# A change to a kernel

A Trainium2 kernel in Tile. Each change is traced through the code before it is run; then its result is given, and at the end why.

## The inputs

From the reference program:

~~~python
D_MODEL = 1024
BATCH = 1
SEQ = 256
DEPTH = 1
N_ATTN_HEADS = 8
HEAD_DIM = 64
ATTN_WIDTH = N_ATTN_HEADS * HEAD_DIM
N_RG_BLOCKS = 8
RG_WIDTH = 512
RG_BLOCK = RG_WIDTH // N_RG_BLOCKS
MIX_WIDTH = ATTN_WIDTH + RG_WIDTH
IN_COLS = 3 * ATTN_WIDTH + 2 * RG_WIDTH
DILATED_PATTERNS = ((128, 1), (512, 4), (2048, 16))
BAND_BLOCK = 64
ROPE_THETA = 10000.0
CONV_WIDTH = 4
CONV_PAD_LEFT = 2
CONV_PAD_RIGHT = 1
RG_C = 8.0
N_MEM = 256
N_CROSS_HEADS = 4
CROSS_HEAD_DIM = 128
CROSS_WIDTH = N_CROSS_HEADS * CROSS_HEAD_DIM
D_FF = 4 * D_MODEL
NORM_EPS = 1e-6
NEG_BIG = -1e30
DEPTH_2 = 2
N_BRANCH = 4
BRANCH_WIDTH = 256
MLA_HEADS = 4
MLA_Q_LORA = 384
MLA_KV_LORA = 128
MLA_NOPE = 64
MLA_ROPE = 32
MLA_V = 64
FNET_GROUPS = 4
FNET_GROUP_DIM = 64
DIFF_HEADS = 4
DIFF_HEAD_DIM = 32
HGRN_HEADS = 4
HGRN_KEY_DIM = 64
HGRN_VAL_DIM = 64
HGRN_CHUNK = 64
D_FF_2 = -(-8 * D_MODEL // (3 * 256)) * 256
Q_BLOCK = 128
EPS = 1e-6
IN_TOTAL = sum(IN_WIDTHS)
_drawn_inputs = setup_inputs
def setup_inputs(seed=0):
    out = dict(first_inputs(seed))
    for name, value in second_inputs(seed + 1).items():
        if name != "x":
            out[name + "_2"] = value
    return out
def setup_inputs(seed=0):
    import zlib
    import numpy as np
    out = dict(_drawn_inputs(seed))
    spreads = {}
    factors = {'rg_a_b': 8.0,
     'rg_x_b': 8.0,
     'norm_cross_g': 8.0,
     'norm_mem_g': 4.862,
     'mla_g_qa_2': 8.0,
     'mla_g_kva_2': 8.0,
     'mla_g_qn_2': 8.0,
     'mla_g_kn_2': 8.0,
     'diff_g_qn_2': 8.0,
     'diff_g_kn_2': 8.0,
     'diff_lk2_2': 3.487,
     'diff_g_sub_2': 8.0,
     'hgrn_g_on_2': 7.758,
     'ln_ffn_2': 3.156}
    for name, (base, spread) in spreads.items():
        noise = np.random.default_rng([zlib.crc32(name.encode()), seed]).standard_normal(out[name].shape)
        drawn = base * np.exp(spread * noise) if base else spread * noise
        out[name] = jnp.asarray(drawn.astype(out[name].dtype))
    for name, factor in factors.items():
        out[name] = (out[name] * factor).astype(out[name].dtype)
    return out
~~~

## The kernel

This version passes the check below. Parts that the changes do not touch are left out, as marked.

~~~python
import math
from contextlib import ExitStack
import numpy as np
import concourse.bass as bass
import concourse.tile as tile
from concourse import mybir
F32 = mybir.dt.float32
F32R = mybir.dt.float32r
BF16 = mybir.dt.bfloat16
I32 = mybir.dt.int32
U8 = mybir.dt.uint8
AF = mybir.ActivationFunctionType
OP = mybir.AluOpType
AX = mybir.AxisListType.X
PSUM = bass.MemoryType.PSUM
T = 256
D = 1024
KD = D // 128
EPS = 1e-6
FF2 = 2816
TB = 8
LAYERS = 2
BRANCHES = (1, 0, 2, 3)
OUT_ORDER = (4, 5, 6, 7, 0, 1, 2, 3)
NL, NX = 3, 4
NW = 5
SB = 8
WARM = 36
G4, H2 = 16, 12
A0, A1 = 2, 4
X0, X1 = 1, 3
D0, D1 = 2, 4
M0, M1 = 1, 2
HA, HR, HM, HN = 200, 100, 100, 400
OFF = {}
_o = 0
for _n, _w in (("c_q", 384), ("c_kv", 128), ("k_rope", 32), ("fnet", 256), ("dq", 256), ("dk", 256),
               ("dv", 256), ("hq", 256), ("hi", 256), ("hff", 256), ("hfb", 256), ("hg", 256),
               ("gate", 4096)):
    OFF[_n] = (_o, _w)
    _o += _w
def _cols(name):
    o, w = OFF[name]
    return np.arange(o, o + w)
def _forget_cols():
    f, b = _cols("hff").reshape(4, 64), _cols("hfb").reshape(4, 64)
    return np.stack([f, b], 1).reshape(-1)
def _krope_cols():
    o, _ = OFF["k_rope"]
    t1, t2 = np.arange(o, o + 16), np.arange(o + 16, o + 32)
    return np.concatenate([t2, t1, t2, t1, t1, t2, t1, t2])
def plan():
    p = []
    r = np.arange
    def f(key, idx, cols, order=None):
        p.append((key, idx, cols, "F" if order is None else order))
    def t(key, idx, cols):
        p.append((key, idx, cols, "T"))
    t("w_in", (0,), 1536 + r(512))
    f("w_in", (0,), r(512))
    f("w_in", (0,), 512 + r(512))
    t("w_in", (0,), 1024 + r(512))
    f("w_in", (0,), 2048 + r(512))
    f("w_ck", (0,), r(512))
    f("w_out", (0,), r(1024), OUT_ORDER)
    f("w_cq", (0,), r(512))
    t("w_cv", (0,), r(512))
    f("w_co", (0,), r(1024))
    f("w_mlp_in", (0,), r(4096))
    f("w_mlp_out", (0,), r(1024))
    for l in range(LAYERS):
        f("w_in_2", (l,), _forget_cols())
        t("w_in_2", (l,), _cols("fnet"))
        for n in ("hq", "hg", "dq", "dk", "c_kv"):
            f("w_in_2", (l,), _cols(n))
        f("w_in_2", (l,), _krope_cols())
        f("w_in_2", (l,), _cols("c_q"))
        t("w_in_2", (l,), np.concatenate([_cols("hi"), _cols("dv")]))
        for n in BRANCHES:
            w = 1024 if n != BRANCHES[-1] else 256
            for o in range(0, 1024, w):
                f("w_in_2", (l,), _cols("gate")[n * 1024 + o:n * 1024 + o + w])
                f("w_branch_2", (l, n), o + r(w))
        f("w_out_2", (l,), r(1024))
        f("w_gate_up_2", (l,), np.concatenate(
            [np.concatenate([j * 128 + r(128), FF2 + j * 128 + r(128)]) for j in range(FF2 // 128)]))
        f("w_down_2", (l,), r(1024))
    return p
def stream_array(inp):
    tiles = []
    for key, idx, cols, kind in plan():
        w = np.asarray(inp[key])[idx][:, cols]
        k, n = w.shape
        w = w.reshape(k // 128, 128, n)
        if not isinstance(kind, str):
            w, kind = w[list(kind)], "F"
        if kind == "F":
            w = w.reshape(k // 128, 128, n // 128, 128).transpose(2, 0, 1, 3).reshape(-1, 128, 128)
        else:
            w = w.reshape(k // 128, 128, n // 128, 128).transpose(0, 2, 1, 3).reshape(-1, 128, 128)
        tiles.append(w)
    a = np.concatenate(tiles, axis=0)
    assert a.shape[0] % TB == 0, a.shape
    return np.ascontiguousarray(a.reshape(-1, TB, 128, 128).transpose(0, 2, 1, 3)).reshape(-1, 128, TB * 128)
class Cols:
    def __init__(self):
        self.at, self.parts, self.n = {}, [], 0
    def add(self, name, a):
        a = np.ascontiguousarray(a, dtype=np.float32).reshape(128, -1)
        self.at[name] = (self.n, a.shape[1])
        self.parts.append(a)
        self.n += a.shape[1]
    def array(self):
        return np.concatenate(self.parts, axis=1)
def fm(v):
    v = np.asarray(v)
    return np.moveaxis(v.reshape((v.shape[0] // 128, 128) + v.shape[1:]), 0, 1)
def rep(v, n):
    return np.tile(np.asarray(v), n)
def mla_rows(odd):
    plain = np.arange(64)
    a, b = 64 + np.arange(16), 80 + np.arange(16)
    return np.concatenate([a, b, b, a, plain] if odd else [plain, a, b, b, a])
def params(inp):
    c = Cols()
    for n in ("norm_mix_g", "norm_mem_g", "norm_cross_g", "norm_mlp_g"):
        c.add(n, fm(inp[n][0]))
    c.add("norm_final_g", fm(inp["norm_final_g"]))
    f32 = np.float32
    c.add("invf", np.tile((f32(10000.0) ** (-np.arange(32, dtype=f32) / f32(32))).astype(f32), 4))
    c.add("conv_w", fm(np.asarray(inp["conv_w"])[0].T))
    c.add("conv_b", fm(inp["conv_b"][0]))
    for n in ("rg_a_b", "rg_x_b", "rg_lambda"):
        c.add(n, fm(np.asarray(inp[n])[0].reshape(2, 512).T).transpose(0, 2, 1))
    for l in range(LAYERS):
        c.add(f"ln_mix{l}", fm(inp["ln_mix_2"][l]))
        c.add(f"ln_ffn{l}", fm(inp["ln_ffn_2"][l]))
        c.add(f"g_qa{l}", fm(inp["mla_g_qa_2"][l]))
        c.add(f"g_kva{l}", fm(inp["mla_g_kva_2"][l]))
        g = np.asarray(inp["mla_g_qn_2"][l])
        g = np.stack([g[mla_rows(0)], g[mla_rows(1)]], 1)
        c.add(f"mqg{l}", g)
        g = np.asarray(inp["mla_g_kn_2"][l])
        c.add(f"mkn{l}", np.concatenate([g[:64], g[:64]]))
        c.add(f"mkr{l}", np.concatenate([rep(np.concatenate([g[80:96], g[64:80]]), 2), rep(g[64:96], 2)]))
        for n, a in (("dgq", "diff_g_qn_2"), ("dgk", "diff_g_kn_2")):
# ... lines 147 to 154 left out
def small_weights(inp, l):
    uq = np.asarray(inp["mla_w_uq_2"][l])
    cols = np.concatenate([h * 96 + mla_rows(h % 2) for h in range(4)])
    uq = uq[:, cols].reshape(3, 128, 512).transpose(1, 0, 2).reshape(128, 1536)
    ukv = np.asarray(inp["mla_w_ukv_2"][l])
    kn = np.concatenate([h * 128 + np.arange(64) for h in range(4)])
    return np.concatenate([uq, ukv[:, kn], ukv[:, kn + 64]], axis=1)
def gate_blocks(inp):
    a = [np.asarray(inp[n])[0].reshape(2, 4, 2, 64, 64) for n in ("rg_a_w", "rg_x_w")]
    a = np.stack(a, 0)
    return np.ascontiguousarray(a.transpose(3, 4, 0, 1, 2, 5)).reshape(2, 64, 16, 64)
def constants():
# ... lines 167 to 169 left out
    c.add("sgn", np.tile(np.repeat([-1.0, 1.0], 32), 2))
    c.add("ssum", np.tile(np.eye(64), (2, 2)))
# ... lines 172 to 210 left out
def masks():
    s = np.arange(128)
    m = np.zeros((128, 7, 128))
    for li in range(7):
        b = 1 << li
        m[:, li] = (s[:, None] // (2 * b) == s[None] // (2 * b)) & (s[:, None] // b != s[None] // b)
    return m.reshape(128, 7 * 128).astype(np.uint8)
def bc(ap, shape):
    return ap.to_broadcast(shape)
class Kern:
    def __init__(self, ctx, tc, a, pcols, ccols, depth=5, ahead=2):
# ... lines 222 to 225 left out
        pool = lambda n, b, **k: ctx.enter_context(tc.tile_pool(name=n, bufs=b, **k))
# ... lines 227 to 248 left out
    def g4(self, name, dt=F32, shape=None):
        return self.gp.tile(shape or [128, 4, T], dt, name=name, tag="g4", bufs=G4)
    def small(self, name, n, dt=F32):
        return self.sp.tile([128, 16], dt, name=name, tag="small", bufs=24)[:, :n]
    def ps(self, name):
        return self.px.tile([128, 512], F32, name=name, tag="px")
    def pso(self, name):
        return self.po.tile([128, 512], F32, name=name, tag="po")
    def psl(self, name):
        return self.pl.tile([128, 512], F32, name=name, tag="pl")
    def C(self, name):
        o, n = self.cc.at[name]
        return self.ct[:, o:o + n]
    def G(self, name):
        o, n = self.pc.at[name]
        return self.pt[:, o:o + n]
    def _dma(self):
        if self.nd >= self.nblk:
            return
        w = self.wp.tile([128, TB * 128], F32, name="w", tag="w", bufs=NW)
# ... lines 269 to 278 left out
    def _split(self):
# ... lines 280 to 286 left out
        hi = self.wp.tile([128, SB * 128], F32R, name="whi", tag="whi", bufs=4)[:, :size * 128]
        lo = self.wp.tile([128, SB * 128], F32R, name="wlo", tag="wlo", bufs=4)[:, :size * 128]
# ... lines 289 to 292 left out
    def wtile(self, n=1):
        t0, size = self.parts[self.pi]
        while self.ns < min(self.pi + 1 + self.ahead, len(self.parts)):
            self._split()
        o = self.ti - t0
        assert o + n <= size
        hi, lo = self.blk_split[self.pi]
        self.ti += n
        if o + n == size:
            self.blk_split.pop(self.pi)
            self.pi += 1
        return hi[:, o * 128:(o + n) * 128], lo[:, o * 128:(o + n) * 128]
    def segment(self, key, idx, ncols, kind):
        assert self.plan[self.seg] == (key, idx, ncols, kind), (self.plan[self.seg], key, idx, ncols, kind)
        self.seg += 1
    def mm3(self, out, wh, wl, xh, xl, first, last, shared=False):
        mm = self.nc.tensor.matmul
        mm(out, wh, xh, start=first, stop=False, skip_group_check=shared)
        mm(out, wh, xl, start=False, stop=False, skip_group_check=shared)
        mm(out, wl, xh, start=False, stop=last, skip_group_check=shared)
    def split(self, hi, lo, src, scale=1.0):
        nc = self.nc
        nc.scalar.activation(hi, src, AF.Copy, scale=scale)
        if isinstance(scale, float) and scale == 1.0:
            nc.vector.tensor_tensor(lo, src, hi.bitcast(F32), op=OP.subtract)
        else:
            nc.vector.scalar_tensor_tensor(lo, src, scale, hi.bitcast(F32), op0=OP.mult, op1=OP.subtract)
    def rpow(self, name, src, n, mul, add):
        v = self.small("v", n)
        self.nc.vector.tensor_scalar(v, src, mul, add, op0=OP.mult, op1=OP.add)
        r = self.small(name, n)
        self.last_pow = self.nc.gpsimd.tensor_tensor(r, v, self.mhalf[:, :n], op=OP.pow)
        return r
    def bcast(self, r, cols, name):
        out = self.ps(name).rearrange("p (c t) -> p c t", t=T)
        for i, s in enumerate(cols):
            for h in range(2):
                x = r[:, h, s]
                n = x.shape[1]
                if n == 1:
                    src = x.to_broadcast([128, 128])
                else:
                    src = self.sp.tile([128, n, 128 // n], F32, name="rep", tag="rep", bufs=4)
                    self.nc.vector.tensor_copy(src, x.rearrange("p (n o) -> p n o", o=1)
                                               .to_broadcast([128, n, 128 // n]))
                    src = src.rearrange("p n o -> p (n o)")
                self.nc.tensor.transpose(out[:, i, h * 128:h * 128 + 128], src, self.C("ident"))
        return out
    def token_sums(self, ps, squares):
        for h in range(2):
            for i, (s, e) in enumerate(squares):
                self.nc.tensor.matmul(ps[:, h], s[:, h * 128:h * 128 + 128], e,
                                      start=(i == 0), stop=(i == len(squares) - 1))
class Norm:
    def __init__(self, K, n=KD, eng=None):
        self.K, self.n, self.k, self.filled = K, n, 0, 0
        self.eng = eng or K.nc.vector
        self.acc = None
    def square(self, src, scale=None):
        K = self.K
        n = src.shape[1]
        o = self.filled % 2
        if o == 0:
            self.sq = K.h2("sq")
        assert o + n <= 2
        if scale is None:
            K.nc.scalar.activation(self.sq[:, o:o + n], src, AF.Square)
        else:
            for c in range(n):
                K.nc.scalar.activation(self.sq[:, o + c], src[:, c], AF.Square, scale=scale[:, c:c + 1])
        self.filled += n
        if self.filled % 2 == 0:
            sq = self.sq
            K.defer(lambda: self.add(sq))
    def add(self, sq):
        K = self.K
        self.k += 2
        if self.acc is None:
            self.acc = sq
        else:
            self.eng.tensor_tensor(self.acc, self.acc, sq, op=OP.add)
        if self.k == self.n:
            a = self.acc
            self.eng.tensor_tensor(a[:, 0], a[:, 0], a[:, 1], op=OP.add)
    def sums(self):
        K = self.K
        assert self.k == self.n
        st = K.ps("ss")[:, :2]
        K.token_sums(st.rearrange("p (h n) -> p h n", h=2), [(self.acc[:, 0], K.C("ones")[:, :1])])
        return st
    def spread(self, r, name):
        K = self.K
        p = K.bcast(r.rearrange("p (h n) -> p h n", h=2), [slice(0, 1)], name + "p")
        b = K.sp.tile([128, T], F32, name=name + "b", tag="rb", bufs=3)
        K.nc.scalar.activation(b, p[:, 0, :], AF.Copy)
        return b
def run(gen):
    for _ in gen:
        pass
def interleave(filler, gens):
    gens = list(gens)
    fill = iter(filler)
    more = True
    while more or gens:
        if more:
            more = next(fill, StopIteration) is not StopIteration
        gens = [g for g in gens if next(g, StopIteration) is not StopIteration]
def advance(gens):
    return [g for g in gens if next(g, StopIteration) is not StopIteration]
def urgent(tc, gen, offset):
    while True:
        with tc.high_priority(offset):
            if next(gen, StopIteration) is StopIteration:
                return
        yield
class Body(Kern):
    def h2(self, name, dt=F32):
        return self.gp.tile([128, 2, T], dt, name=name, tag="h2", bufs=H2)
    def own(self, name, shape=None):
        return self.gp.tile(shape or [128, 2, T], F32, name=name, tag=name, bufs=1)
    def defer(self, f, n=1):
        while len(self.deferred) <= n:
            self.deferred.append([])
        self.deferred[n].append(f)
    def tick(self):
        if self.deferred:
            for f in self.deferred.pop(0):
                f()
    def boundary(self):
        self.tick()
        self.flush()
    def flush(self):
        p, self.pend = self.pend, []
        for f, a in p:
            f(*a)
    def lin(self, key, idx, M, act, consume, K=KD, fine=False, half=False, m0=0):
        self.segment(key, idx, M * 128, "F")
        for m in range(0, M, 2):
            n = min(2, M - m)
            ps = self.psl("pl").rearrange("p (c t) -> p c t", c=2)
            one = fine and m + 2 >= M
            for c in range(n):
                for k in range(K):
                    wh, wl = self.wtile()
                    xh, xl = act(k)
                    self.mm3(ps[:, c, :], wh, wl, xh, xl, k == 0, k == K - 1)
                self.tick()
                if c == n - 1 or one:
                    self.flush()
                if one:
                    consume(m0 + m + c, ps[:, c:c + 1], 1)
                if half and c < n - 1:
                    yield
            if n == 1:
                self.tick()
            if not one:
                self.pend.append((consume, (m0 + m, ps[:, :n], n)))
            yield
    def lin_w(self, key, idx, M, act, consume, K=KD, fine=False):
        self.segment(key, idx, M * 128, "F")
        mm = self.nc.tensor.matmul
        for m in range(0, M, 2):
            ps = self.pw.tile([128, 2, 2, T], F32, name="pw", tag="pw")
            one = fine and m + 2 >= M
            for c in range(2):
                for k in range(K):
                    wh, wl = self.wtile()
                    x = act(k)
                    mm(ps[:, c], wh, x, start=k == 0, stop=False, skip_group_check=True)
                    mm(ps[:, c, 0], wl, x[:, 0], start=False, stop=k == K - 1, skip_group_check=True)
                self.tick()
                if c == 1 or one:
                    self.flush()
                if one:
                    consume(m + c, ps[:, c:c + 1], 1)
            if not one:
                self.pend.append((consume, (m, ps, 2)))
            yield
    def joined(self, ps, n, name):
        t = self.h2(name)[:, :n]
        self.nc.scalar.activation(t, ps[:, :, 1], AF.Copy)
        self.nc.vector.tensor_tensor(t, ps[:, :, 0], t, op=OP.add)
        return t
    def lin_k(self, key, idx, M, act, consume, K=KD):
        self.segment(key, idx, M * 128, "T")
        ps = [self.ps("plk").rearrange("p (c t) -> p c t", c=2) for _ in range(M // 2)]
        for k in range(K):
            wh, wl = self.wtile(M)
            xh, xl = act(k)
            for c in range(M):
                s = slice(c * 128, c * 128 + 128)
                self.mm3(ps[c // 2][:, c % 2], wh[:, s], wl[:, s], xh, xl, k == 0 and c % 2 == 0, k == K - 1, True)
            if k >= K - 2:
                self.tick()
        for c in range(0, M, 2):
            self.pend.append((consume, (c, ps[c // 2], 2)))
        yield
    def lin_t(self, key, idx, ncols, act, consume, K=KD, steps=2):
        self.segment(key, idx, ncols, "T")
        ps = [self.psl("pl") for _ in range(2)]
        mm = self.nc.tensor.matmul
        for k in range(K):
            wh, wl = self.wtile(ncols // 128)
            xh, xl = act(k)
            for h in range(2):
                o = ps[h][:, :ncols]
                s = slice(h * 128, h * 128 + 128)
                mm(o, xh[:, s], wh, start=(k == 0), stop=False)
                mm(o, xh[:, s], wl, start=False, stop=False)
                mm(o, xl[:, s], wh, start=False, stop=(k == K - 1))
            if k % 2:
                self.boundary()
                if k < K - 1 and (k + 1) % (K // steps) == 0:
                    yield
        for h in range(2):
            consume(h, ps[h][:, :ncols])
        yield
    def drive(self, items):
        active = []
        for it in items:
            what, g = it if isinstance(it, tuple) else ("run", it)
            if what in ("start", "begin"):
                if what == "start":
                    self.flush()
                active.append(g)
            elif what == "need":
                self.flush()
                run(g)
            else:
                for _ in (g() if what == "lin" else g):
                    active = advance(active)
    def softmax(self, ps, scale, bias=None, normalize=True):
        nc = self.nc
        number = isinstance(scale, float)
        mx = self.small("mx", 2)
        src = ps
        if bias is not None:
            src = self.h2("sb")
            for q in range(2):
                nc.vector.tensor_tensor_reduce(src[:, q], ps[:, q], bias[:, q], 1.0, -3.0e38,
                                               OP.add, OP.max, mx[:, q:q + 1])
        else:
            nc.vector.tensor_reduce(mx, ps, AX, OP.max)
        nm = self.small("nm", 2)
        if number:
            nc.vector.tensor_scalar(nm, mx, -scale, None, op0=OP.mult)
        else:
            nc.vector.scalar_tensor_tensor(nm, mx, -1.0, scale, op0=OP.mult, op1=OP.mult)
        p = self.h2("p")
        den = self.small("den", 2)
        for q in range(2):
            nc.scalar.activation(p[:, q], src[:, q], AF.Exp, bias=nm[:, q:q + 1],
                                 scale=scale if number else scale[:, q:q + 1], accum_out=den[:, q:q + 1])
        rd = self.small("rd", 2)
        nc.vector.reciprocal(rd, den)
        if normalize:
            for q in range(2):
                nc.vector.tensor_scalar(p[:, q], p[:, q], rd[:, q:q + 1], None, op0=OP.mult)
        return p, rd
    def times(self, p, r):
        for q in range(2):
            self.nc.scalar.activation(p[:, q], p[:, q], AF.Copy, scale=r[:, q:q + 1])
    def transpose_p(self, p):
        pt = self.ps("ptp").rearrange("p (k t) -> p k t", k=2)
        for k in range(2):
            for q in range(2):
                self.nc.tensor.transpose(pt[:, k, q * 128:q * 128 + 128], p[:, q, k * 128:k * 128 + 128],
                                         self.C("ident"))
        s = self.h2("pts")
        self.nc.scalar.activation(s, pt, AF.Copy)
        return s
    def swap(self, src, n):
        s = self.h2("sw")
        for b in range(0, 128, n):
            o = b ^ n
            self.nc.sync.dma_start(s[o:o + n], src[b:b + n])
        return s
    def square(self, src, name="sq"):
        s = self.h2(name)
        self.nc.scalar.activation(s, src, AF.Square)
        return s
    def setup(self):
        nc, a, cst = self.nc, self.a, self.cst
        self.h = cst.tile([128, KD, T], F32, name="h")
        self.misc = cst.tile([128, 512], F32, name="misc")
        self.pt = cst.tile([128, a["P"].shape[1]], F32, name="pt")
        self.ct = cst.tile([128, a["C"].shape[1]], F32, name="ct")
        self.xx = cst.tile([128, KD, 2, T], F32R, name="xx")
        self.xh, self.xl = self.xx[:, :, 0], self.xx[:, :, 1]
        z = cst.tile([128, 128], BF16, name="warm")
# ... lines 583 to 598 left out
    def setup_late(self):
        nc, a, cst = self.nc, self.a, self.cst
        self.gb = [self.g4(f"gb{i}", shape=[128, 8, 128]) for i in range(2)]
        for i in range(2):
            nc.gpsimd.memset(self.gb[i], 0.0)
            for s in range(2):
                nc.sync.dma_start(self.gb[i][64 * s:64 * s + 64, :, 64 * s:64 * s + 64],
                                    a["gw"][s, :, 8 * i:8 * i + 8])
    def load_mem(self):
        self.mem = [self.g4(f"mem{i}") for i in range(2)]
        for i in range(2):
            self.nc.sync.dma_start(self.mem[i], self.a["memT"][:, 4 * i:4 * i + 4])
    def derived(self):
# ... lines 612 to 616 left out
        nc.vector.tensor_tensor(ab, t, lam, op=OP.max)
        one = self.misc[:, 16:24]
        nc.gpsimd.memset(one, math.e)
        nab = self.small("l2", 8)
        nc.vector.tensor_scalar(nab, ab, -1.0, None, op0=OP.mult)
        u = self.small("l3", 8)
        nc.gpsimd.tensor_tensor(u, one, nab, op=OP.pow)
        d = self.small("l4", 8)
        nc.vector.tensor_scalar(d, u, 2.0, None, op0=OP.add)
# ... lines 626 to 652 left out
    def rope_tables(self):
# ... lines 654 to 657 left out
        def new():
            n[0] += 1
            return buf[(n[0] - 1) // 16][:, (n[0] - 1) % 16]
        def ts(x, s1, s2, o0, o1):
            y = new()
            g.tensor_scalar(y, x, s1, s2, op0=o0, op1=o1)
            return y
        def tt(x, y, op):
            z = new()
            g.tensor_tensor(z, x, y, op=op)
            return z
        MAGIC = 12582912.0
        def rnd(x, s):
            return ts(ts(x, s, MAGIC, OP.mult, OP.add), -MAGIC, 1.0, OP.add, OP.mult)
        def mul(x, s):
            return ts(x, s, 0.0, OP.mult, OP.add)
        C = (6.283203125, -1.7818063497543335e-05, 2.430837753308879e-10)
# ... lines 675 to 684 left out
        def turns(k, parts):
            w = mul(k, parts[0])
            w = tt(w, rnd(w, 1.0), OP.subtract)
            w = tt(w, mul(k, parts[1]), OP.add)
            return tt(w, mul(k, parts[2]), OP.add)
# ... lines 690 to 707 left out
        self.rope = cst.tile([128, 2, T], F32, name="rope")
    def rope_spread(self):
# ... lines 710 to 713 left out
        sel = self.gp.tile([128, 4, 128], F32, name="sel", tag="h2", bufs=H2)
# ... lines 715 to 723 left out
    def prep(self, src, k0, norm, g, xh, xl, n):
        for k in range(k0, k0 + n):
            self.split(xh[:, k], xl[:, k], src[:, k], scale=g[:, k:k + 1])
        norm.square(src[:, k0:k0 + n])
    def act(self, xh, xl):
        return lambda k: (xh[:, k], xl[:, k])
    def norm_later(self, norm, name, at=2, width=D):
        out = {}
        def first():
            out["r"] = self.rpow(name + "r", norm.sums(), 2, 1.0 / width, EPS)
        def second():
            out["b"] = norm.spread(out["r"], name)
        def ahead(f):
            with self.tc.high_priority(HN):
                f()
        self.defer(lambda: ahead(first), at)
        self.defer(lambda: ahead(second), at + 1)
        return out
    def bT(self, b, c=2):
        return b.rearrange("p (o t) -> p o t", o=1).to_broadcast([128, c, T])
    def block1(self):
        nc = self.nc
        V = nc.vector
# ... lines 747 to 749 left out
        for j in range(8):
            self.prep(h, j, n1, self.G("norm_mix_g"), self.xh, self.xl, 1)
        r1 = self.norm_later(n1, "n1", 1)
        self.derived()
        tables = self.rope_tables()
# ... lines 755 to 779 left out
        def c_u(k, ps, n):
            V.tensor_tensor(ut[:, k:k + n], ps, self.bT(r1["b"], n), op=OP.mult)
# ... lines 782 to 788 left out
        def c_rope(dst):
            def f(k, ps, n):
                qe = self.h2("qe")
                V.tensor_tensor(qe, ps, self.bT(r1["b"]), op=OP.mult)
                sw = self.swap(qe, 32)
                def later():
                    V.tensor_tensor(qe, qe, self.bT(self.rope[:, 0]), op=OP.mult)
                    V.tensor_tensor(sw, sw, self.bT(self.rope[:, 1]), op=OP.mult)
                    V.tensor_tensor(dst[:, k:k + 2], qe, sw, op=OP.add)
                self.defer(later)
            return f
# ... lines 800 to 833 left out
                last = nc.scalar.activation(s, tr, AF.Tanh)
                V.scalar_tensor_tensor(ti, ti, 1.0, uc, op0=OP.add, op1=OP.mult)
                yield
                nc.scalar.activation(e, e, AF.Identity, bias=1.0)
                V.scalar_tensor_tensor(tr, s, 1.0, e, op0=OP.add, op1=OP.mult)
                V.scalar_tensor_tensor(e, tr, 4.0, e, op0=OP.subtract, op1=OP.mult)
                V.tensor_tensor(ti, ti, e, op=OP.mult)
                pre.append((tr, ti, s, e))
                yield
            with self.tc.issue_after(last.ins):
                for tr, ti, s, e in pre:
                    nc.scalar.activation(s, s, AF.Sqrt, scale=1.0 / 16)
            yield
            for z, (tr, ti, s, e) in enumerate(pre):
                V.tensor_tensor(ti, ti, s, op=OP.mult)
                nc.scalar.activation(e, e, AF.Identity, bias=self.minus, scale=-0.5)
                for k in range(4):
                    if z == 0:
                        V.tensor_tensor_scan(tr[:, k], e[:, k], ti[:, k], 0.0, OP.mult, OP.subtract)
                    else:
                        V.tensor_tensor_scan(tr[:, k, ::-1], e[:, k, ::-1], ti[:, k, ::-1], 0.0,
                                             OP.mult, OP.subtract)
                yield
            self.hh = pre[0][0]
            V.tensor_tensor(self.hh, pre[0][0], pre[1][0], op=OP.add)
        rg = urgent(self.tc, rglru(), HR)
        def late():
            self.load_mem()
            for _ in range(3):
                yield
            self.rope_spread()
            yield
        yt = self.g4("yt")
        def c_y(k, ps, n):
            y = yt[:, k:k + 2]
            V.tensor_tensor(y, ps, self.bT(r1["b"]), op=OP.mult)
            w = self.h2("yw")
            nc.scalar.activation(w, y, AF.Square, scale=math.sqrt(0.044715))
            V.scalar_tensor_tensor(w, w, 1.0, y, op0=OP.add, op1=OP.mult)
            nc.scalar.activation(w, w, AF.Tanh, scale=math.sqrt(2 / math.pi))
            V.scalar_tensor_tensor(y, w, 1.0, y, op0=OP.add, op1=OP.mult)
        vv = self.g4("vv", shape=[128, 2, 512])
        def c_v(half, ps):
            nc.scalar.activation(vv[:, half], ps, AF.Copy, scale=r1["r"][:, half:half + 1])
        mix_h = [self.g4(f"mxh{i}", F32R) for i in range(2)]
        mix_l = [self.g4(f"mxl{i}", F32R) for i in range(2)]
        lnc = self.h2("lnc")
        o, n = self.cc2.at["lnc"]
        nc.sync.dma_start(lnc.rearrange("p q t -> p (q t)"), self.a["C2"][:, o:o + n])
        def attention():
            yield
            live = {}
            po = None
            for s in range(8 + A1):
                if s < 8:
                    c, r0 = divmod(s, 2)
                    r = slice(64 * r0, 64 * r0 + 64)
                    ps = self.ps("sc").rearrange("p (q t) -> p q t", q=2)
                    for q in range(2):
                        nc.tensor.matmul(ps[:, q], qr[r, c, q * 128:q * 128 + 128], kr[r, c], start=True, stop=True)
                    live[s] = self.softmax(ps, 0.125, lnc)[0]
                if 0 <= s - A0 < 8:
                    live[s - A0] = self.transpose_p(live[s - A0])
                if 0 <= s - A1:
                    hd = s - A1
                    if hd % 4 == 0:
                        po = self.pso("po").rearrange("p (c t) -> p c t", c=2)
                    pt = live.pop(hd)
                    o = po[64 * (hd % 2):64 * (hd % 2) + 64, (hd // 2) % 2]
                    for k in range(2):
                        nc.tensor.matmul(o, vv[:, k, hd * 64:hd * 64 + 64], pt[:, k], start=(k == 0), stop=(k == 1))
                    if hd % 4 == 3:
                        i = 2 * (hd // 4)
                        self.split(mix_h[0][:, i:i + 2], mix_l[0][:, i:i + 2], po)
                yield
        def rec():
            for i in (0, 2):
                y = yt[:, i:i + 2]
                V.tensor_tensor(y, y, self.hh[:, i:i + 2], op=OP.mult)
                self.split(mix_h[1][:, i:i + 2], mix_l[1][:, i:i + 2], y, scale=0.5)
            yield
        ck = self.g4("ck")
        cv = self.g4("cv", shape=[128, 2, 512])
        mact = lambda k: (mh[k // 4][:, k % 4], ml[k // 4][:, k % 4])
        def c_ck(k, ps, n):
            V.tensor_tensor(ck[:, k:k + 2], ps, self.bT(rm["b"]), op=OP.mult)
        def c_cv(half, ps):
            nc.scalar.activation(cv[:, half], ps, AF.Copy, scale=rm["r"][:, half:half + 1])
        lw = lambda c: self.lin("w_in", (0,), 4, x, c, half=True)
        mp = mem_prep()
        at = urgent(self.tc, attention(), HA)
        self.drive([("begin", late()), ("begin", rg), lw(c_rope(qr)), ("begin", mp), lw(c_rope(kr)),
                    ("start", at), self.lin_t("w_in", (0,), 512, x, c_v, steps=4), lw(c_y),
                    self.lin("w_ck", (0,), 4, mact, c_ck, half=True), ("need", rg), ("need", rec()), ("need", at)])
        self.flush()
        n2 = Norm(self)
        xact = self.act(self.xh, self.xl)
        def residual(norm, g, scale=None, also=None):
            def f(k, ps, n):
                hs = h[:, k:k + n]
                if scale is None:
                    V.tensor_tensor(hs, ps, hs, op=OP.add)
                else:
                    t = self.joined(ps, n, "rs")
                    V.tensor_tensor(t, t, self.bT(scale["b"], n), op=OP.mult)
                    V.tensor_tensor(hs, hs, t, op=OP.add)
                self.prep(h, k, norm, g, self.xh, self.xl, n)
                if also:
                    also[0].square(hs, also[1][:, k:k + n])
            return f
        self.residual = residual
        xmix = lambda k: (mix_h[OUT_ORDER[k] // 4][:, k % 4], mix_l[OUT_ORDER[k] // 4][:, k % 4])
        run(self.lin("w_out", (0,), 8, xmix,
                     residual(n2, self.G("norm_cross_g")), fine=True))
        self.flush()
        r2 = self.norm_later(n2, "n2")
        cq = self.g4("cq")
        def c_cq(k, ps, n):
            V.tensor_tensor(cq[:, k:k + n], ps, self.bT(r2["b"], n), op=OP.mult)
        ch, cl = self.g4("ch", F32R), self.g4("cl", F32R)
        def cross():
            live = {}
            po = None
            for s in range(4 + X1):
                if s < 4:
                    ps = self.ps("sc").rearrange("p (q t) -> p q t", q=2)
                    for q in range(2):
                        nc.tensor.matmul(ps[:, q], cq[:, s, q * 128:q * 128 + 128], ck[:, s], start=True, stop=True)
                    live[s] = self.softmax(ps, float(128 ** -0.5))[0]
                if 0 <= s - X0 < 4:
                    live[s - X0] = self.transpose_p(live[s - X0])
                if 0 <= s - X1:
                    hd = s - X1
                    if hd % 2 == 0:
                        po = self.pso("po").rearrange("p (c t) -> p c t", c=2)
                    pt = live.pop(hd)
                    for k in range(2):
                        nc.tensor.matmul(po[:, hd % 2], cv[:, k, hd * 128:hd * 128 + 128], pt[:, k],
                                         start=(k == 0), stop=(k == 1))
                    if hd % 2:
                        self.split(ch[:, hd - 1:hd + 1], cl[:, hd - 1:hd + 1], po)
                yield
        at = urgent(self.tc, cross(), HA)
        self.drive([self.lin("w_cq", (0,), 4, xact, c_cq, half=True), ("start", at),
                    self.lin_t("w_cv", (0,), 512, mact, c_cv, steps=4), ("need", at)])
        n3 = Norm(self)
        run(self.lin("w_co", (0,), 8, self.act(ch, cl), residual(n3, self.G("norm_mlp_g")), K=4, fine=True))
        self.flush()
        r3 = self.norm_later(n3, "n3")
        hid = [self.g4(f"hd{i}", F32R, [128, 2, 2, T]) for i in range(16)]
        def c_mlp(k, ps, n):
            t = self.joined(ps, n, "rl")
            t2 = self.h2("rl2")
            V.scalar_tensor_tensor(t2, t, 0.0, t, op0=OP.max, op1=OP.mult)
            self.split(hid[k // 2][:, :, 0], hid[k // 2][:, :, 1], t2)
        run(self.lin_w("w_mlp_in", (0,), 32, lambda k: self.xx[:, k], c_mlp))
        self.flush()
        b3 = r3["b"]
        V.tensor_tensor(b3, b3, b3, op=OP.mult)
        n4, n5 = Norm(self), Norm(self)
        gg = self.misc[:, 240:248]
        V.tensor_tensor(gg, self.G("norm_final_g"), self.G("ln_mix0"), op=OP.mult)
        run(self.lin_w("w_mlp_out", (0,), 8, lambda k: hid[k // 2][:, k % 2],
                     residual(n4, gg, scale=r3, also=(n5, self.G("norm_final_g"))), K=32, fine=True))
        self.flush()
        return n4, n5
    def between(self, n4, n5):
        V, h = self.nc.vector, self.h
        out = {}
        def first():
            r4 = self.rpow("n4r", n4.sums(), 2, 1.0 / D, EPS)
            s = self.small("n5s", 2)
            V.tensor_tensor(s, n5.sums(), r4, op=OP.mult)
            V.tensor_tensor(s, s, r4, op=OP.mult)
            r5 = self.rpow("n5r", s, 2, 1.0 / D, EPS)
            out["r4"] = r4
            out["r"] = self.small("n45", 2)
            V.tensor_tensor(out["r"], r5, r4, op=OP.mult)
        def second():
            out["b"] = n4.spread(out["r"], "n45")
            out["b4"] = n4.spread(out["r4"], "n4")
        def third():
            for k in range(KD):
                V.scalar_tensor_tensor(h[:, k], h[:, k], self.G("norm_final_g")[:, k:k + 1], out["b4"],
                                       op0=OP.mult, op1=OP.mult)
                if k % 2:
                    yield
        self.defer(first, 2)
        self.defer(second, 3)
        self.closing = third()
        return out
    def hgrn_bounds(self):
        V = self.nc.vector
        lb = self.G("lb").rearrange("p (l n) -> p l n", l=2)
        d = self.small("lbd", 4)
        V.tensor_tensor(d, lb[:, 1], lb[:, 0], op=OP.subtract)
        t = self.small("lbt", 4)
        self.nc.scalar.activation(t, d, AF.Tanh, scale=0.5)
        self.cA = self.misc[:, 200:208].rearrange("p (a b) -> p a b", a=2)
        self.cB = self.misc[:, 208:216].rearrange("p (a b) -> p a b", a=2)
        V.memset(self.cA[:, 0], 0.5)
        V.memset(self.cB[:, 0], 0.5)
        V.tensor_scalar(self.cB[:, 1], t, -0.25, 0.25, op0=OP.mult, op1=OP.add)
        V.tensor_scalar(self.cA[:, 1], t, 0.25, 0.75, op0=OP.mult, op1=OP.add)
        self.cN = self.misc[:, 216:224].rearrange("p (a b) -> p a b", a=2)
        V.tensor_scalar(self.cN, self.cB, -1.0, None, op0=OP.mult)
    def diff_lambdas(self):
        nc, V = self.nc, self.nc.vector
        lq = self.h2("lq")
        lq = lq.rearrange("p c t -> p (c t)")[:, :256]
        a = self.a["lq"]
        nc.sync.dma_start(lq, bass.AP(tensor=a.tensor, offset=a.offset, ap=[[0, 128], [1, 256]]))
        q = lq.rearrange("p (l n i d) -> p l n i d", l=2, n=2, i=2)
        pr = self.h2("lqp").rearrange("p c t -> p (c t)")[:, :128].rearrange("p (l n d) -> p l n d", l=2, n=2)
        for l in range(2):
            V.tensor_tensor(pr[:, l], q[:, l, :, 0], q[:, l, :, 1], op=OP.mult)
        sm = self.small("lqs", 4)
        V.tensor_reduce(sm, pr.rearrange("p l n d -> p (l n) d"), AX, OP.add)
        e = self.small("lqe", 4)
        ec = self.misc[:, 224:228]
        nc.gpsimd.memset(ec, math.e)
        nc.gpsimd.tensor_tensor(e, ec, sm, op=OP.pow)
        self.lam = self.misc[:, 232:234]
        for l in range(2):
            init = 0.8 - 0.6 * math.exp(-0.3 * l)
            V.tensor_tensor(self.lam[:, l:l + 1], e[:, 2 * l:2 * l + 1], e[:, 2 * l + 1:2 * l + 2], op=OP.subtract)
            V.tensor_scalar(self.lam[:, l:l + 1], self.lam[:, l:l + 1], init, None, op0=OP.add)
    def layer(self, l, rx, nxt):
        nc = self.nc
        V = nc.vector
        h = self.h
        x = self.act(self.xh, self.xl)
        sw = [self.g4(f"sw{i}") for i in range(2)]
        for i in range(2):
            nc.sync.dma_start(sw[i].rearrange("p c t -> p (c t)"), self.a["S"][l, :, i * 1024:(i + 1) * 1024])
        sw = [w.rearrange("p c t -> p (c t)") for w in sw]
        uq = lambda k, hd: (sw[0], sw[1])[(k * 512 + hd * 128) // 1024][:, (k * 512 + hd * 128) % 1024:][:, :128]
        ukn, uv = sw[1][:, 512:768], sw[1][:, 768:1024]
        lam_init = 0.8 - 0.6 * math.exp(-0.3 * l)
        tabs, dt = self.g4("tabs"), self.g4("dt")
        o, _ = self.cc2.at["qtab"]
        nc.sync.dma_start(tabs[:, :3].rearrange("p c t -> p (c t)"), self.a["C2"][:, o:o + 3 * T])
        o, _ = self.cc2.at["dcos"]
        nc.sync.dma_start(dt[:, 0:3:2], bass.AP(tensor=self.a["C2"].tensor, offset=self.a["C2"].offset + o,
                                                ap=[[self.a["C2"].shape[1], 128], [0, 2], [1, T]]))
        nc.sync.dma_start(dt[:, 1:4:2], bass.AP(tensor=self.a["C2"].tensor, offset=self.a["C2"].offset + o + T,
                                                ap=[[self.a["C2"].shape[1], 128], [0, 2], [1, T]]))
        tq, tk = tabs[:, 0:2], tabs[:, 2]
        for i in range(2):
            V.tensor_scalar(tq[:, i], tq[:, i], self.G(f"mqg{l}")[:, i:i + 1], None, op0=OP.mult)
        V.tensor_scalar(tk, tk, self.G(f"mkr{l}"), None, op0=OP.mult)
        for i, n in enumerate(("dgq", "dgk")):
            V.tensor_scalar(dt[:, 2 * i], dt[:, 2 * i], self.G(f"{n}{l}"), None, op0=OP.mult)
            V.tensor_scalar(dt[:, 2 * i + 1], dt[:, 2 * i + 1], self.G(f"{n}s{l}"), None, op0=OP.mult)
        gc = self.small("gc", 2)
        V.tensor_scalar(gc[:, 0:1], self.G(f"g_sub{l}"), 1.0 - lam_init, None, op0=OP.mult)
        V.tensor_scalar(gc[:, 1:2], self.G(f"g_on{l}"), 0.5, None, op0=OP.mult)
        oh = [self.g4(f"oh{i}", F32R) for i in range(2)]
        ol = [self.g4(f"ol{i}", F32R) for i in range(2)]
        def out_split(n, src):
            i, o = divmod(2 * n, 4)
            self.split(oh[i][:, o:o + 2], ol[i][:, o:o + 2], src)
        def scaled(dst):
            def f(k, ps, n):
                V.tensor_tensor(dst[:, k:k + n], ps, self.bT(rx["b"], n), op=OP.mult)
            return f
# ... lines 1100 to 1105 left out
        vh = self.g4("vh", shape=[128, 2, 512])
        at = [self.g4(f"at{i}", shape=[128, 8, 128]) for i in range(2)]
        tots = [self.sp.tile([128, 512 >> i], F32, name=f"tot{i}", tag=f"tot{i}", bufs=1) for i in range(2)]
        def c_forget(k, ps, n):
            t = self.h2("zt")
            V.tensor_tensor(t, ps, self.bT(rx["b"]), op=OP.mult)
            nc.scalar.activation(t, t, AF.Tanh, scale=0.5)
            for c in range(2):
                i = k + c
                a, b = self.cA[:, l, i:i + 1], self.cB[:, l, i:i + 1]
                nc.scalar.activation(fz[:, i], t[:, c], AF.Identity, bias=a, scale=b)
                nc.scalar.activation(hk[:, i], t[:, c], AF.Identity, bias=b, scale=self.cN[:, l, i:i + 1])
        def c_hq(j, ps, n):
            for par in range(2):
                r, o = slice(64 * par, 64 * par + 64), slice(64 - 64 * par, 128 - 64 * par)
                V.tensor_tensor(q0[r, par::2], ps[r], rx["b"][r].rearrange("p (o t) -> p o t", o=1)
                                .to_broadcast([64, 2, T]), op=OP.mult)
                nc.scalar.activation(q0[o, par::2], q0[r, par::2], AF.Copy)
        def c_hg(j, ps, n):
            V.tensor_tensor(hgt, ps, self.bT(rx["b"]), op=OP.mult)
            nc.scalar.activation(hgt, hgt, AF.Tanh, scale=0.5)
        def hgrn():
            ad, ao = at
            V.tensor_tensor(hq, q0, fz, op=OP.mult)
            yield
# ... lines 1131 to 1142 left out
            mk = self.sp.tile([128, 1024], U8, name="mk", tag="rb", bufs=3)[:, :896]
            nc.sync.dma_start(mk, self.a["M"])
            for li in range(7):
                B = 1 << li
                nb = 512 // B
                qz = self.gp.tile([128, 4, T], F32, name="qz", tag="qz", bufs=2)
                nc.gpsimd.memset(qz, 0.0)
                for z in range(2):
                    half = lambda a: a[rows[z]].rearrange("p h (n s b) -> p (h n) s b", s=2, b=B)[:, :, 1 - z]
                    nc.scalar.activation(half(qz), half(hq), AF.Copy)
                for hp in range(2):
                    ps = self.ps("ph").rearrange("p (k t) -> p k t", k=4)
# ... lines 1155 to 1161 left out
                    def view(a, o, *dims):
                        a = a[rows[z]]
                        return bass.AP(tensor=a.tensor, offset=a.offset + o, ap=[list(a.ap[0]), *dims])
# ... lines 1165 to 1211 left out
            def stack(dst, src, order):
                parts = [self.h2("dhi", F32R), self.h2("dlo", F32R)]
                self.split(*parts, src)
                for r0 in range(4):
                    for i, p in enumerate(order):
                        nc.sync.dma_start(dst[r0 // 2][32 * i:32 * i + 32, r0 % 2::2].bitcast(F32),
                                          parts[p][32 * r0:32 * r0 + 32].bitcast(F32))
# ... lines 1219 to 1258 left out
        def c_kv(j, ps, n):
            V.tensor_tensor(ckv, ps[:, 0], rx["b"], op=OP.mult)
        def c_kr(j, ps, n):
            V.tensor_tensor(kro, ps[:, 0], rx["b"], op=OP.mult)
# ... lines 1263 to 1358 left out
        fx = self.own("fx")
        def c_vh(half, ps):
            nc.scalar.activation(vh[:, half], ps, AF.Copy, scale=rx["r"][:, half:half + 1])
        def c_fx(half, ps):
            nc.scalar.activation(fx[:, half], ps, AF.Copy, scale=rx["r"][:, half:half + 1])
        def fnet():
            dft = self.own("dft")
            o, _ = self.cc2.at["dft"]
            nc.sync.dma_start(dft.rearrange("p s n -> p (s n)"), self.a["C2"][:, o:o + 2 * T])
            pf = self.ps("pf").rearrange("p (c t) -> p c t", c=2)
# ... lines 1369 to 1374 left out
            py = self.ps("py").rearrange("p (c t) -> p c t", c=2)
# ... lines 1376 to 1387 left out
        L = (l,)
# ... lines 1389 to 1391 left out
        def c_gate(n, m):
            if m == 0:
                gates[n] = [self.g4(f"gt{i}") for i in range(2)]
            def f(k, ps, c):
                t = self.h2("gz")
                V.tensor_tensor(t, ps, self.bT(rx["b"]), op=OP.mult)
                i, o = divmod(k, 4)
                nc.scalar.activation(gates[n][i][:, o:o + 2], t, AF.Tanh, scale=0.5)
            return f
# ... lines 1401 to 1405 left out
            def f(k, ps, c):
                i, o = divmod(k, 4)
                g, a = gates[n][i][:, o:o + c], acc[i][:, o:o + c]
                if n == BRANCHES[0]:
                    V.scalar_tensor_tensor(a, g, 1.0, ps, op0=OP.add, op1=OP.mult)
                else:
                    V.scalar_tensor_tensor(g, g, 1.0, ps, op0=OP.add, op1=OP.mult)
                    V.tensor_tensor(a, a, g, op=OP.add)
                if n == BRANCHES[-1]:
                    self.split(mh[i][:, o:o + c], ml[i][:, o:o + c], a, scale=0.5)
            return f
        mixers = {n: urgent(self.tc, m, HM) for n, m in ((3, hgrn()), (2, diff()), (0, mla()), (1, fnet()))}
        items = [self.lin(k2, L, 4, x, c_forget), self.lin_t(k2, L, 256, x, c_fx), ("start", mixers[1]), self.lin(k2, L, 2, x, c_hq), ("start", mixers[3]),
                 self.lin(k2, L, 2, x, c_hg), self.lin(k2, L, 2, x, scaled(dqe)), self.lin(k2, L, 2, x, scaled(dke)),
                 ("start", mixers[2]),
                 self.lin(k2, L, 1, x, c_kv), self.lin(k2, L, 1, x, c_kr), self.lin(k2, L, 3, x, scaled(cq)),
                 ("start", mixers[0]),
                 self.lin_t(k2, L, 512, x, c_vh)]
        for n in BRANCHES:
            if n == BRANCHES[2] and self.closing:
                items.append(("begin", self.closing))
                self.closing = None
            M = 8 if n != BRANCHES[-1] else 2
            for m in range(0, 8, M):
                items.append(("lin", lambda n=n, m=m, M=M: self.lin(k2, L, M, x, c_gate(n, m), m0=m)))
                items.append(("need", mixers[n]))
                items.append(("lin", lambda n=n, m=m, M=M: self.lin(
                    "w_branch_2", (l, n), M,
                    lambda k: (oh[n // 2][:, 2 * (n % 2) + k], ol[n // 2][:, 2 * (n % 2) + k]), c_merge(n, m),
                    K=2, m0=m)))
        self.drive(items)
        self.flush()
        n6 = Norm(self)
        run(self.lin("w_out_2", L, 8, lambda k: (mh[k // 4][:, k % 4], ml[k // 4][:, k % 4]),
                     self.residual(n6, self.G(f"ln_ffn{l}")), fine=True))
        self.flush()
        r6 = self.norm_later(n6, "n6")
        fw = [self.g4(f"fw{i}", F32R, [128, 2, 2, T]) for i in range(11)]
        def c_glu(k, ps, n):
            t = self.joined(ps, n, "gl")
            V.tensor_tensor(t[:, 0], t[:, 0], r6["b"], op=OP.mult)
            nc.scalar.activation(t[:, 0], t[:, 0], AF.Silu)
            V.tensor_tensor(t[:, 1], t[:, 0], t[:, 1], op=OP.mult)
            f = fw[k // 4][:, k // 2 % 2]
            self.split(f[:, 0], f[:, 1], t[:, 1])
# ... lines 1451 to 1469 left out
    def block2(self, n4, n5, out):
# ... lines 1471 to 1474 left out
        for l in range(LAYERS):
            last = l == LAYERS - 1
            norm = None if last else Norm(self)
            def nxt(r6, last=last, norm=norm, l=l):
                if not last:
                    return self.residual(norm, self.G(f"ln_mix{l + 1}"), scale=r6)
                def f(k, ps, n):
                    t = self.joined(ps, n, "rs")
                    V.tensor_tensor(t, t, self.bT(r6["b"], n), op=OP.mult)
                    V.tensor_tensor(t, t, h[:, k:k + n], op=OP.add)
                    self.nc.sync.dma_start(out[:, k:k + n], t)
                return f
            run(self.layer(l, rx, nxt))
            self.flush()
            if not last:
                rx = self.norm_later(norm, "nx")
def emit(tc, a, pcols, ccols, out):
    with ExitStack() as ctx:
        K = Body(ctx, tc, a, pcols, ccols)
        K.block2(*K.block1(), out)
# ... lines 1495 to 1510 left out
def kernel(**inputs):
# ... lines 1512 to 1516 left out
    for name, x in arr.items():
        x = np.ascontiguousarray(x)
        arrays[f"in_{name}_dram"] = x
        a[name] = nc.dram_tensor(f"in_{name}_dram", x.shape, mybir.dt.from_np(x.dtype), kind="ExternalInput").ap()
    out = nc.dram_tensor("out_0_dram", (128, KD, T), F32, kind="ExternalOutput").ap()
# ... lines 1522 to 1527 left out
~~~

## The check

Each version is built for the chip and then run in the instruction-level simulator with its race detector on. The run must end, and the outputs must be finite and agree with the reference within bounds. A version can fail by a data race, a semaphore race, a deadlock, NaN or inf, wrong values, a read of memory that it has not written, or a refusal by the build. The simulator fills memory that was never written with NaN and refuses most reads of bytes that still belong to an earlier tile. Tile gives a tile its slot at its first write; tiles of one tag take their slots in the order in which the code first writes them, while other ready work may be reordered; a deadlock over slots is found when the kernel is built.

## Change 1, to the kernel above

~~~diff
--- before.py
+++ after.py
@@ -437,7 +437,7 @@
                     xh, xl = act(k)
                     self.mm3(ps[:, c, :], wh, wl, xh, xl, k == 0, k == K - 1)
                 self.tick()
-                if c == n - 1 or one:
+                if c == n - 1 or one or half:
                     self.flush()
                 if one:
                     consume(m0 + m + c, ps[:, c:c + 1], 1)
@@ -946,12 +946,14 @@
         run(self.lin("w_out", (0,), 8, xmix,
                      residual(n2, self.G("norm_cross_g")), fine=True))
         self.flush()
-        r2 = self.norm_later(n2, "n2")
+        r2 = self.norm_later(n2, "n2", 1)
         cq = self.g4("cq")
         def c_cq(k, ps, n):
             V.tensor_tensor(cq[:, k:k + n], ps, self.bT(r2["b"], n), op=OP.mult)
         ch, cl = self.g4("ch", F32R), self.g4("cl", F32R)
         def cross():
+            yield
+            yield
             live = {}
             po = None
             for s in range(4 + X1):
@@ -974,7 +976,7 @@
                         self.split(ch[:, hd - 1:hd + 1], cl[:, hd - 1:hd + 1], po)
                 yield
         at = urgent(self.tc, cross(), HA)
-        self.drive([self.lin("w_cq", (0,), 4, xact, c_cq, half=True), ("start", at),
+        self.drive([("begin", at), self.lin("w_cq", (0,), 4, xact, c_cq, half=True),
                     self.lin_t("w_cv", (0,), 512, mact, c_cv, steps=4), ("need", at)])
         n3 = Norm(self)
         run(self.lin("w_co", (0,), 8, self.act(ch, cl), residual(n3, self.G("norm_mlp_g")), K=4, fine=True))
~~~

### Trace

1. The diff, hunk by hunk.
 - `lin`: the flush condition gains `or half`. It moves `consume` calls (reads of `psl` tiles) one half-step earlier in the q, k, y, `w_ck` and `w_cq` projections.
 - `norm_later(n2, "n2", 1)`: `first` goes to `deferred[1]` and `second` to `deferred[2]`, each one tick earlier.
 - `cross()`: two bare yields before `live = {}`.
 - `drive`: `("begin", at)` stands before the `w_cq` lin and replaces `("start", at)` after it. Touched: `cq`, `ck`, `cv` (tag g4), `sc`, `po`, `ch`, `cl`.

2. Hunk 1 at the first `lw(c_rope(qr))`: does the earlier flush reach `c_u` before `r1["b"]` exists? `norm_later(n1, "n1", 1)` puts the adds and `first` in slot 1 and `second` in slot 2. If the u projection is the `lin_k` that the plan puts first, it ticks at k=6 (empty) and k=7 (adds, `first`), and the next tick, at c=0 at the latest, runs `second`. `self.tick()` stands above `self.flush()`, so b is set. The lines between are left out, so this rests on that reading.

3. Hunk 1 and rope: `c_rope` for k=0 is now called at m=2, c=0, after the third yield-level tick of the lin, and defers `later` by 1. The next tick (c=1) pops the empty slot; `later` runs at the first tick of the kr lin. `late()` has then been advanced four times: `load_mem`, two bare steps, then `rope_spread()`. The table is written in program order before `later` reads it. For `w_ck`, `rm["b"]` comes from `mem_prep`, which is left out; nothing is concluded about it.

4. Hunk 2: is `n2.k == 8` when `first` runs? In `w_out` with fine=True, the consume for k=7 comes after the c=1 tick and leaves `deferred = [[add3],[add4]]`. `norm_later` at 1 makes `[[add3],[add4, first],[second]]`. Within one tick the list runs in order, so `add4` brings k to 8 before `norm.sums()` asserts. That closes.

5. Hunks 3 and 4, `w_cq` lin (M=4, half=True: four yields). Each `advance` makes one `next` on `urgent`, which is one `next` on `cross`.
 - m=0, c=0: tick runs add3; flush is empty; yield; cross takes bare yield one.
 - m=0, c=1: tick runs add4 and `first`; `c_cq(0)` goes to pend; yield; bare yield two.
 - m=2, c=0: tick runs `second`, b exists; the new flush calls `c_cq(0)`, writing `cq[:, 0:2]`; yield; cross s=0 reads `cq[:, 0]`. Written.
 - m=2, c=1: `c_cq(2)` goes to pend; yield; s=1 reads `cq[:, 1]`. Written; `transpose_p` for head 0.
 
6. The `w_cv` `lin_t` (K=8, steps=4, `K // steps` = 2) yields at k=1, 3, 5 and once after the consume loop.
 - k=1: `boundary()` flushes `c_cq(2)`, writing `cq[:, 2:4]`; yield; s=2 reads `cq[:, 2]`. Written.
 - k=3: yield; s=3 reads `cq[:, 3]`, also written. With X1=3, `0 <= s - X1` now holds and hd=0.

 Is `cv` written at this point? The s=3 step issues `matmul(po[:, hd % 2], cv[:, k, hd * 128:hd * 128 + 128], pt[:, k], ...)`. The only printed writer is `c_cv`: `nc.scalar.activation(cv[:, half], ps, AF.Copy, ...)`. It is called by `for h in range(2): consume(h, ps[h][:, :ncols])`, which stands after the whole k loop. At k=3 the `w_cv` sums are half accumulated and no consume has run.
 - k=5: s=4, hd=1 reads `cv` again, still before its writer.
 - final yield: s=5, hd=2, after `c_cv`.

7. Count check against the passing version. There `at` starts after the `w_cq` lin: s=0, 1, 2 fall on the yields at k=1, 3, 5, and s=3 falls on the yield after the consumes, so hd=0 finds `cv` written. The new version advances `cross` four extra times and adds only two bare yields, so every s comes two yields earlier. s=3 moves from the final yield to the yield at k=3.

8. Could scheduling rescue it? Dependencies follow the order in which the code makes the accesses. The reads of `cv` by hd=0 and hd=1 precede both writes, so there is no read-after-write edge; the later `c_cv` writes can only be ordered behind those reads. `cv` is a fresh g4 tile, and its slot comes at the first write, so the reads find a tile with no contents. `high_priority(HA)` only pulls them earlier.

9. Remaining: `ck` is consumed before this drive by the `self.flush()` after the earlier one. `po` has both heads' matmuls, and `split` into `ch`, `cl` follows at hd=1. Fewer pending `psl` tiles add no pressure on that pool.

10. Weighing: the cq, norm and rope timings close in steps 3 to 5; `mem_prep` remains unseen. The read of `cv` at s=3 and s=4 ahead of `c_cv` is certain on every schedule. The forecast is a read of memory never written, met for heads 0 and 1 of the cross attention; a builder stopping on the slotless tile is the less likely label.

Verdict before the run: it reads memory that it has not written, or goes out of bounds (chance of passing: 3 in 100).

### Result

The version read memory that it had not written, or went out of bounds.

~~~text
RuntimeError: Attempt to read data for sbuf tensor cv_487 (id: 100) accessed memory that's potentially conflicting with
  - s_934 (line 250, 
~~~

## Trying a fix

Steps 6 and 7 already found this: the message's `cv_487` is the `cv` tile that `cross` reads at s=3 and s=4, ahead of `c_cv`, and `s_934` names another tile on those bytes; the text is cut after line 250. A repair must put hd=0 after both consumes; raising `X1` keeps the early scores.

~~~diff
--- before.py
+++ after.py
@@ -29,5 +29,5 @@
 G4, H2 = 16, 12
 A0, A1 = 2, 4
-X0, X1 = 1, 3
+X0, X1 = 1, 5
 D0, D1 = 2, 4
 M0, M1 = 1, 2
~~~

With `X1` at 5, hd=0 comes at s=5, which falls on the last yield of the `w_cv` `lin_t`, after both `c_cv` calls. Scores and transposes keep their early steps. All four heads' `pts` tiles are now held at s=4, four of the twelve h2 slots, and none of the writes that `cv` waits for needs an h2 tile. The unseen risk is a left-out use of `X1` or a second fault from the earlier flush. Chance of passing: 89 in 100.

The patched version passed the check.

The run confirms that head 0 at s=5 finds `cv` written; the patched version was not run on a chip. The patch cures the fault and keeps the early start, both bare yields and the earlier flush. It gives up only the early place of the value matmuls. By the count of step 7, two more bare yields in `cross` would also mend it (not run), at the cost of the early scores. The earlier flush was not tested alone.

## Why change 1 failed

The rule is that a read which the code makes before the write that should fill its bytes gets no read-after-write edge from that write. That a tile gets its slot at its first write comes from the stated check, and the order comes from the code. Before the change, s=3 fell on the final yield of the `w_cv` `lin_t`, after both consumes, and that placing protected the reads.

A chip would be harmed too (not run): heads 0 and 1 would multiply by bytes that are not their values.

The trace in hindsight. The forecast was right. Step 6 decided it: "At k=3 the `w_cv` sums are half accumulated and no consume has run", and step 7 confirmed the shift. One detail of step 9 is false: the last `c_ck` is flushed by the `("need", rg)` item inside the earlier `drive`, not by the `self.flush()` after it. Its conclusion, that `ck` is written before this drive, holds. The result settles step 10's doubt between an unwritten read and a builder stop: the message is a refused read of `cv` over bytes potentially conflicting with another tile. Which head's read was refused is not printed; head 0 is likely. Step 2 rested on left-out lines for the u projection, and step 3 left `mem_prep` open; the patched version, which keeps the earlier flush and passed, shows both uses holding.

To carry over. When a generator is started earlier or delayed by bare yields, recount which yield of the driving projections each stage meets, and check every tile it reads, including one whose writer runs only after a projection's whole k loop.
